# A change to a kernel

A Trainium2 kernel in Tile. Each change is traced through the code before it is run; then its result is given, and at the end why.

## The inputs

From the reference program:

~~~python
D_MODEL = 1024
BATCH = 1
SEQ = 256
DEPTH = 1
HEAD_DIM = 64
MOBA_HEADS = 8
MOBA_WIDTH = MOBA_HEADS * HEAD_DIM
MOBA_BLOCK = 256
MOBA_TOPK = 3
MOBA_Q_CHUNK = 16
DIFF_HEADS = 4
DIFF_QK_DIM = HEAD_DIM
DIFF_V_DIM = 2 * HEAD_DIM
DIFF_WIDTH = DIFF_HEADS * DIFF_V_DIM
MIX_WIDTH = MOBA_WIDTH + DIFF_WIDTH
IN_SPLITS = (MOBA_WIDTH, MOBA_WIDTH, MOBA_WIDTH,
             DIFF_HEADS * 2 * DIFF_QK_DIM, DIFF_HEADS * 2 * DIFF_QK_DIM, DIFF_WIDTH)
IN_COLS = sum(IN_SPLITS)
ATTN_Q_BLOCK = 128
ROPE_THETA = 10000.0
EPS = 1e-6
NEG_INF = -1e30
PEER_HEADS = 8
PEER_NKEYS = 128
PEER_EXPERTS = PEER_NKEYS * PEER_NKEYS
PEER_DK = 256
PEER_HALF = PEER_DK // 2
PEER_TOPK = 16
PEER_TOK_CHUNK = 128
kernel_name = "hymba_moba_diffattn_peer_layer"
_drawn_inputs = setup_inputs
def setup_inputs(seed: int = 0) -> dict:
    key = jax.random.key(seed)
    ks = jax.random.split(key, 20)
    f32 = jnp.float32
    def nrm(k, shape, scale):
        return jax.random.normal(k, shape, f32) * scale
    def gain(k, shape):
        return 1.0 + 0.01 * jax.random.normal(k, shape, f32)
    L = DEPTH
    return {
        "x": jax.random.normal(ks[0], (BATCH, SEQ, D_MODEL), f32),
        "attn_norm": gain(ks[1], (L, D_MODEL)),
        "w_in": nrm(ks[2], (L, D_MODEL, IN_COLS), D_MODEL ** -0.5),
        "q_norm_moba": gain(ks[3], (L, HEAD_DIM)),
        "k_norm_moba": gain(ks[4], (L, HEAD_DIM)),
        "q_norm_diff": gain(ks[5], (L, 2, DIFF_QK_DIM)),
        "k_norm_diff": gain(ks[6], (L, 2, DIFF_QK_DIM)),
        "lambda_q1": nrm(ks[7], (L, DIFF_QK_DIM), 0.1),
        "lambda_k1": nrm(ks[8], (L, DIFF_QK_DIM), 0.1),
        "lambda_q2": nrm(ks[9], (L, DIFF_QK_DIM), 0.1),
        "lambda_k2": nrm(ks[10], (L, DIFF_QK_DIM), 0.1),
        "moba_out_gain": gain(ks[11], (L, MOBA_HEADS, HEAD_DIM)),
        "diff_out_gain": gain(ks[12], (L, DIFF_HEADS, DIFF_V_DIM)),
        "w_out": nrm(ks[13], (L, MIX_WIDTH, D_MODEL), MIX_WIDTH ** -0.5),
        "ffn_norm": gain(ks[14], (L, D_MODEL)),
        "peer_query": nrm(ks[15], (L, D_MODEL, PEER_HEADS * PEER_DK), D_MODEL ** -0.5),
        "peer_sub_keys": nrm(ks[16], (L, PEER_HEADS, 2, PEER_NKEYS, PEER_HALF), PEER_HALF ** -0.5),
        "peer_down": nrm(ks[17], (L, PEER_EXPERTS, D_MODEL), D_MODEL ** -0.5),
        "peer_up": nrm(ks[18], (L, PEER_EXPERTS, D_MODEL), (PEER_HEADS * PEER_TOPK) ** -0.5),
    }
def setup_inputs(seed=0):
    import zlib
    import numpy as np
    out = dict(_drawn_inputs(seed))
    spreads = {}
    factors = {'attn_norm': 4.422,
     'q_norm_moba': 8.0,
     'k_norm_moba': 8.0,
     'q_norm_diff': 8.0,
     'k_norm_diff': 8.0,
     'lambda_k1': 29.152,
     'lambda_q2': 26.11,
     'lambda_k2': 38.515,
     'moba_out_gain': 50.525,
     'diff_out_gain': 64.0,
     'ffn_norm': 64.0,
     'lambda_q1': 8.0}
    for name, (base, spread) in spreads.items():
        noise = np.random.default_rng([zlib.crc32(name.encode()), seed]).standard_normal(out[name].shape)
        drawn = base * np.exp(spread * noise) if base else spread * noise
        out[name] = __import__('jax').numpy.asarray(drawn.astype(out[name].dtype))
    for name, factor in factors.items():
        out[name] = (out[name] * factor).astype(out[name].dtype)
    return out
~~~

## The kernel

This version passes the check below. Lines that stand in the diff are not repeated here, as marked.

~~~python
import math
from contextlib import ExitStack
import numpy as np
import concourse.bass as bass
import concourse.tile as tile
from concourse import mybir
from concourse._compat import with_exitstack
FT = mybir.dt.float32
BF = mybir.dt.bfloat16
I32 = mybir.dt.int32
U32 = mybir.dt.uint32
AF = mybir.ActivationFunctionType
OP = mybir.AluOpType
AX = mybir.AxisListType
PSUM = bass.MemoryType.PSUM
P = 128
T = 256
NT = 2
D = 1024
KC = D // P
HD = 64
EPS = 1e-6
NKEY = 128
TOPK = 16
PH = 8
# ... lines 26 to 47 stand in the diff
        hs = []
        for hf in range(2):
            w = wts.tile([P, KC // 2, 512], FT, name="w")
# ... lines 51 to 87 stand in the diff
        V.tensor_scalar(v, ssq, 1.0 / mean, EPS, op0=OP.mult, op1=OP.add)
        V.tensor_scalar(dst.bitcast(I32), v.bitcast(I32), 1, None, op0=OP.arith_shift_right)
        V.tensor_scalar(dst.bitcast(I32), dst.bitcast(I32), -1, 0x5F3759DF, op0=OP.mult, op1=OP.add)
        for _ in range(3):
            V.tensor_tensor(a, dst, v, op=OP.mult)
            V.scalar_tensor_tensor(a, a, -0.5, dst, op0=OP.mult, op1=OP.mult)
# ... lines 94 to 195 stand in the diff
                V.tensor_reduce(m, pss[par], axis=AX.X, op=OP.max)
                V.tensor_scalar(m, m, -scale, None, op0=OP.mult)
                for j in range(hb):
                    hd = b0 + 2 * j + par
                    S.activation(ex[:, hd], pss[par][:, j], AF.Exp, scale=scale, bias=mx[:, hd:hd + 1],
                                 accum_out=z[:, hd:hd + 1])
        rz = small.tile([P, 8], FT, name="rz")
        V.reciprocal(rz, z)
        if grp == DIFF:
            cf = small.tile([P, 4], FT, name="cf")
            rzv = rz.rearrange("p (h m) -> p h m", m=2)
            V.tensor_scalar(cf, rzv[:, :, 1], nlam, None, op0=OP.mult)
            for h in range(4):
# ... lines 209 to 234 stand in the diff
            S.copy(o, po)
            V.tensor_scalar(sq, o, 2.0 ** 67, -2.0 ** 67, op0=OP.min, op1=OP.max)
            S.activation(sq, sq, AF.Square, scale=2.0 ** -8)
            V.tensor_reduce(ss, sq, axis=AX.X, op=OP.add)
            fin = small.tile([P, nm], FT, name="fin")
            V.tensor_scalar(fin, ss, 2.0 ** 112, None, op0=OP.is_lt)
            V.tensor_scalar(ss, ss, 2.0 ** 112, None, op0=OP.min)
            rsqrt(rs, ss, nm, dv * 2.0 ** -16)
            V.tensor_tensor(rs, rs, fin, op=OP.mult)
        else:
            V.tensor_tensor(o, po, bc(rz, dv), op=OP.mult)
            S.activation(sq, o, AF.Square)
            V.tensor_reduce(ss, sq, axis=AX.X, op=OP.add)
            rsqrt(rs, ss, nm, dv)
        c0 = 512 * (1 - grp)
# ... lines 250 to 396 stand in the diff
    import concourse.bacc as bacc
    from concourse.bass_utils import run_bass_kernel_spmd
    f = lambda a: np.asarray(a)
    x2d = f(x)[0]
    order = [3, 4, 0, 1, 5, 2]
    win = f(w_in)[0].reshape(KC, P, 6, 512).transpose(2, 1, 0, 3)[order]
    wout = f(w_out)[0].reshape(KC, P, 2, 512).transpose(2, 1, 0, 3)
# ... lines 404 to 409 stand in the diff
    og = np.concatenate([f(moba_out_gain).reshape(-1), f(diff_out_gain).reshape(-1)])
    inv = 1.0 / (np.float32(10000.0) ** (np.arange(0, HD, 2, dtype=np.float32) / np.float32(HD)))
    ang = np.arange(T, dtype=np.float32)[:, None] * inv[None, :].astype(np.float32)
# ... lines 413 to 418 stand in the diff
        ("an", f(attn_norm)[0].reshape(KC, P).T),
        ("fn", f(ffn_norm)[0]),
        ("win", win),
        ("qkg", qkg),
        ("lam", lam),
        ("og", og),
        ("wout", wout),
# ... lines 426 to 432 stand in the diff
    for name, a in ins:
# ... lines 434 to 441 stand in the diff
~~~

## The check

Each version is built for the chip and then run in the instruction-level simulator with its race detector on. The run must end, and the outputs must be finite and agree with the reference within bounds. A version can fail by a data race, a semaphore race, a deadlock, NaN or inf, wrong values, a read of memory that it has not written, or a refusal by the build. The simulator fills memory that was never written with NaN and refuses most reads of bytes that still belong to an earlier tile. Tile gives a tile its slot at its first write; tiles of one tag take their slots in the order in which the code first writes them, while other ready work may be reordered; a deadlock over slots is found when the kernel is built.

## Change 1, to the kernel above

~~~diff
--- before.py
+++ after.py
@@ -26,22 +26,35 @@
 NSEL = PH * TOPK
 NEG = -1e30
 LAM0 = 0.8 - 0.6 * math.exp(-0.3 * 0)
-NPAIR = [16, 8, 5, 4, 3, 2, 2, 2] + [1] * 8
-NCAND = sum(NPAIR)
-SB = 2
+PAIRS = [(a, b) for a in range(TOPK) for b in range(TOPK) if (a + 1) * (b + 1) <= TOPK]
+NCAND = len(PAIRS)
+RUNS = ((0, 1, 0, 8), (1, 1, 0, 4), (2, 1, 0, 2), (3, 1, 0, 2), (4, 4, 0, 1),
+        (0, 1, 8, 8), (1, 1, 4, 4), (2, 1, 2, 3), (3, 1, 2, 2), (4, 1, 1, 2), (5, 3, 1, 1), (8, 8, 0, 1))
+NHALF = 20
+SEGS = ((0, 1, 16), (1, 1, 8), (2, 1, 5), (3, 1, 4), (4, 1, 3), (5, 1, 2), (6, 1, 2), (7, 1, 2), (8, 8, 1))
+GT = 104
+ST = T - GT
+T0D = P - GT
+RING = 5
+TRING = 4
+LAG = 16
+H_R, S_R, H_G, S_G = 2, 2, 1, 1
 @with_exitstack
 def hymba_peer_kernel(ctx, tc, xT_d, x_d, an_d, fn_d, win_d, qkg_d, lam_d, og_d, wout_d,
-                      wq_d, sk_d, uv_d, rope_d, out_d):
+                      wq_d, sk_d, uv_d, dn_d, rope_d, iop_d, outa_d, outb_d):
     nc = tc.nc
     V, S, G, PE = nc.vector, nc.scalar, nc.gpsimd, nc.tensor
+    ctx.enter_context(tc.manual_schedule())
+    left, right = ExitStack(), ExitStack()
     const = ctx.enter_context(tc.tile_pool(name="const", bufs=1))
     small = ctx.enter_context(tc.tile_pool(name="small", bufs=3))
-    work = ctx.enter_context(tc.tile_pool(name="work", bufs=2))
-    one = ctx.enter_context(tc.tile_pool(name="one", bufs=1))
-    wts = ctx.enter_context(tc.tile_pool(name="wts", bufs=4))
-    gat = ctx.enter_context(tc.tile_pool(name="gat", bufs=5))
-    psA = ctx.enter_context(tc.tile_pool(name="psA", bufs=4, space=PSUM))
-    psB = ctx.enter_context(tc.tile_pool(name="psB", bufs=4, space=PSUM))
+    psA = ctx.enter_context(tc.tile_pool(name="psA", bufs=5, space=PSUM))
+    psP = ExitStack()
+    psB = psP.enter_context(tc.tile_pool(name="psB", bufs=3, space=PSUM))
+    wts = left.enter_context(tc.tile_pool(name="wts", bufs=6))
+    rt1 = left.enter_context(tc.tile_pool(name="rt1", bufs=1))
+    att = right.enter_context(tc.tile_pool(name="att", bufs=1, side="right"))
+    aw = right.enter_context(tc.tile_pool(name="aw", bufs=2, side="right"))
     def bcast(dst, src, n):
         nc.scalar.dma_start(dst, bass.AP(tensor=src.tensor, offset=src.offset, ap=[[0, P], [1, n]]))
     def load_w(src):
@@ -51,37 +64,36 @@
             nc.sync.dma_start(w, src[:, hf * 4:hf * 4 + 4])
             hs.append(w)
         return lambda k: hs[k // 4][:, k % 4]
-    xT, x_sb = [], []
-    for tt in range(NT):
-        t = const.tile([P, KC, P], FT, name=f"xT{tt}")
-        xT.append(t)
-        t = const.tile([P, D], FT, name=f"x{tt}")
-        x_sb.append(t)
+    def ps():
+        return psA.tile([P, 512], FT, name="psA")
+    xT = [att.tile([P, KC, P], FT, name=f"xT{t}") for t in range(NT)]
+    x2 = [const.tile([P, D], FT, name=f"x{t}", tag=f"x{t}") for t in range(NT)]
+    an = att.tile([P, KC], FT, name="an")
     nc.scalar.dma_start(xT[0], xT_d[0])
-    an = const.tile([P, KC], FT, name="an")
     nc.scalar.dma_start(an, an_d)
-    nc.scalar.dma_start(x_sb[0], x_d[0:P])
-    rope = one.tile([P, NT, 2, HD], FT, name="rope")
+    nc.scalar.dma_start(x2[0], x_d[0:P])
+    nc.scalar.dma_start(xT[1], xT_d[1])
+    nc.scalar.dma_start(x2[1], x_d[P:])
+    rope = att.tile([P, NT, 2, HD], FT, name="rope")
     nc.scalar.dma_start(rope, rope_d)
-    qkg = one.tile([P, 2, 6, HD], FT, name="qkg")
+    qkg = att.tile([P, 2, 6, HD], FT, name="qkg")
     bcast(qkg, qkg_d, 2 * 6 * HD)
-    lamt = one.tile([P, 4, HD], FT, name="lamt")
+    lamt = att.tile([P, 4, HD], FT, name="lamt")
     bcast(lamt, lam_d, 4 * HD)
-    og = const.tile([P, D], FT, name="og")
+    og = att.tile([P, D], FT, name="og")
     bcast(og, og_d, D)
-    fn = const.tile([P, D], FT, name="fn")
+    fn = att.tile([P, D], FT, name="fn")
     bcast(fn, fn_d, D)
-    sk = const.tile([P, 2 * PH, NKEY], FT, name="sk")
-    ij = one.tile([P, P], I32, name="ij")
+    ij = att.tile([P, P], I32, name="ij")
     G.iota(ij, pattern=[[1, P]], base=0, channel_multiplier=-1)
     ident = const.tile([P, P], FT, name="ident")
     V.tensor_scalar(ident, ij, 0.0, None, op0=OP.is_equal)
-    identb = const.tile([P, P], BF, name="identb")
+    identb = att.tile([P, P], BF, name="identb")
     V.tensor_scalar(identb, ij, 0.0, None, op0=OP.is_equal)
-    maskb = const.tile([P, P], BF, name="maskb")
+    maskb = att.tile([P, P], BF, name="maskb")
     V.tensor_scalar(maskb, ij, 0.0, NEG, op0=OP.is_gt, op1=OP.mult)
-    iota50 = const.tile([P, NCAND], FT, name="iota50")
-    G.iota(iota50, pattern=[[1, NCAND]], base=0, channel_multiplier=0, allow_small_or_imprecise_dtypes=True)
+    iota = const.tile([P, NKEY], FT, name="iota")
+    G.iota(iota, pattern=[[1, NKEY]], base=0, channel_multiplier=0, allow_small_or_imprecise_dtypes=True)
     def rsqrt(dst, ssq, n, mean):
         v = small.tile([P, n], FT, name="rs_v")
         a = small.tile([P, n], FT, name="rs_a")
@@ -94,102 +106,100 @@
             V.scalar_tensor_tensor(dst, a, 1.5, dst, op0=OP.add, op1=OP.mult)
     def bc(t, n):
         return t[:, :, None].to_broadcast([P, t.shape[1], n])
+    r1 = []
+    for tt in range(NT):
+        junk = aw.tile([P, D], FT, name="junk", tag="ex")
+        ss = small.tile([P, 1], FT, name="ss1")
+        S.activation(junk, x2[tt], AF.Square, accum_out=ss)
+        r = att.tile([P, 1], FT, name=f"r1_{tt}")
+        V.tensor_tensor(xT[tt], xT[tt], bc(an, P), op=OP.mult)
+        rsqrt(r, ss, 1, D)
+        r1.append(r)
     ropeC, ropeS = [], []
     for tt in range(NT):
-        c = const.tile([P, 6, HD], FT, name=f"rC{tt}")
-        s = const.tile([P, 6, HD], FT, name=f"rS{tt}")
+        c = att.tile([P, 6, HD], FT, name=f"rC{tt}")
+        s = att.tile([P, 6, HD], FT, name=f"rS{tt}")
         G.tensor_tensor(c, qkg[:, 0], rope[:, tt, 0, None, :].to_broadcast([P, 6, HD]), op=OP.mult)
         G.tensor_tensor(s, qkg[:, 1], rope[:, tt, 1, None, :].to_broadcast([P, 6, HD]), op=OP.mult)
         ropeC.append(c)
         ropeS.append(s)
-    le = small.tile([P, 2], FT, name="le")
-    lj = one.tile([P, HD], FT, name="lj")
+    le = att.tile([P, 2], FT, name="le")
+    lj = att.tile([P, HD], FT, name="lj")
     for m in range(2):
         V.scalar_tensor_tensor(lj, lamt[:, 2 * m], 1.0, lamt[:, 2 * m + 1], op0=OP.mult, op1=OP.mult,
                                accum_out=le[:, m:m + 1])
     S.activation(le, le, AF.Exp)
-    nlam = const.tile([P, 1], FT, name="nlam")
+    nlam = att.tile([P, 1], FT, name="nlam")
     V.tensor_tensor(nlam, le[:, 1:2], le[:, 0:1], op=OP.subtract)
     V.tensor_scalar(nlam, nlam, -LAM0, None, op0=OP.add)
     V.tensor_scalar(og[:, 512:], og[:, 512:], 1.0 - LAM0, None, op0=OP.mult)
-    kTs, vals = {}, {}
     scale = HD ** -0.5
     DIFF, MOBA = 0, 1
-    def norm_in(tt):
-        if tt:
-            nc.scalar.dma_start(xT[tt], xT_d[tt])
-            nc.scalar.dma_start(x_sb[tt], x_d[tt * P:(tt + 1) * P])
-        junk = one.tile([P, D], FT, name="junk")
-        ss = small.tile([P, 1], FT, name="ss1")
-        S.activation(junk, x_sb[tt], AF.Square, accum_out=ss)
-        r = const.tile([P, 1], FT, name=f"r1_{tt}")
-        rsqrt(r, ss, 1, D)
-        V.tensor_tensor(xT[tt], xT[tt], bc(an, P), op=OP.mult)
-        return r
-    def proj(tt, ci, r1):
-        w = load_w(win_d[ci])
-        ps = psA.tile([P, 512], FT, name="psA")
+    GRP = {0: (2, 2), 1: (4, 2), 2: (0, 1), 3: (1, 1)}
+    W, qk, vals, pend, soft, outs, mixT = {}, {}, {}, {}, {}, {}, {}
+    def proj(ci, tt):
+        if tt == 0:
+            W[ci] = load_w(win_d[ci])
+        p = psB.tile([P, 512], FT, name="psB")
         for k in range(KC):
-            PE.matmul(ps, lhsT=xT[tt][:, k], rhs=w(k), start=(k == 0), stop=(k == KC - 1))
+            PE.matmul(p, lhsT=xT[tt][:, k], rhs=W[ci](k), start=(k == 0), stop=(k == KC - 1))
         if ci >= 4:
-            v = const.tile([P, 512], FT, name=f"v{ci}_{tt}")
-            S.activation(v, ps, AF.Copy, scale=r1)
+            v = att.tile([P, 512], FT, name=f"v{ci}_{tt}")
+            S.activation(v, p, AF.Copy, scale=r1[tt])
             vals[ci - 4, tt] = v
-            return None
-        pr = work.tile([P, 8, HD], FT, name="pr")
-        S.activation(pr.rearrange("p h d -> p (h d)"), ps, AF.Copy, scale=r1)
-        sq = work.tile([P, 8, HD], FT, name="sq")
-        S.activation(sq.rearrange("p h d -> p (h d)"), ps, AF.Square, scale=r1)
+            return
+        pr = aw.tile([P, 8, HD], FT, name="pr")
+        S.activation(pr.rearrange("p h d -> p (h d)"), p, AF.Copy, scale=r1[tt])
+        sq = aw.tile([P, 8, HD], FT, name="sq")
+        S.activation(sq.rearrange("p h d -> p (h d)"), p, AF.Square, scale=r1[tt])
         ss = small.tile([P, 8], FT, name="ssq")
         V.tensor_reduce(ss, sq, axis=AX.X, op=OP.add)
         rs = small.tile([P, 8], FT, name="rsq")
         rsqrt(rs, ss, 8, HD)
-        g0, n = ((2, 2), (4, 2), (0, 1), (1, 1))[ci]
-        prv = pr.rearrange("p (h m) d -> p h m d", m=n)
-        o = work.tile([P, 8, HD], FT, name="qo")
-        t = work.tile([P, 8, HD], FT, name="qt")
-        ov = o.rearrange("p (h m) d -> p h m d", m=n)
-        tv = t.rearrange("p (h m) d -> p h m d", m=n)
+        g0, n = GRP[ci]
         nh = 8 // n
+        o = aw.tile([P, 8, HD], FT, name="qo")
+        t = aw.tile([P, 8, HD], FT, name="qt")
+        prv, ov, tv = (a.rearrange("p (h m) d -> p h m d", m=n) for a in (pr, o, t))
         for m in range(n):
-            C, S_ = ropeC[tt], ropeS[tt]
-            V.tensor_tensor(ov[:, :, m], prv[:, :, m], C[:, None, g0 + m, :].to_broadcast([P, nh, HD]), op=OP.mult)
             for hf in range(2):
                 a = slice(hf * 32, hf * 32 + 32)
                 b = slice(32 - hf * 32, 64 - hf * 32)
                 G.tensor_tensor(tv[:, :, m, a], prv[:, :, m, b],
-                                S_[:, None, g0 + m, a].to_broadcast([P, nh, 32]), op=OP.mult)
-        V.tensor_tensor(o, o, t, op=OP.add)
+                                ropeS[tt][:, None, g0 + m, a].to_broadcast([P, nh, 32]), op=OP.mult)
+            V.tensor_tensor(ov[:, :, m], prv[:, :, m],
+                            ropeC[tt][:, None, g0 + m, :].to_broadcast([P, nh, HD]), op=OP.mult)
+        G.tensor_tensor(o, o, t, op=OP.add)
         V.tensor_tensor(o, o, bc(rs, HD), op=OP.mult)
-        pt = psA.tile([P, 4, P], FT, name="psA")
-        of = o.rearrange("p h d -> p (h d)")
+        pend[ci, tt] = o
+    def turn(ci, tt):
+        of = pend.pop((ci, tt)).rearrange("p h d -> p (h d)")
+        pt = ps().rearrange("p (a b) -> p a b", b=P)
         for b in range(4):
             PE.transpose(pt[:, b], of[:, b * P:(b + 1) * P], ident)
-        if ci % 2:
-            qk = const.tile([P, 4, P], FT, name=f"kT{ci}_{tt}")
-            kTs[ci // 2, tt] = qk
-        else:
-            qk = one.tile([P, 4, P], FT, name=f"qT{ci}")
-        S.copy(qk, pt)
-        return qk
-    def scores(tt, grp, qT):
+        q = att.tile([P, 4, P], FT, name=f"qk{ci}_{tt}")
+        S.copy(q, pt)
+        qk[ci, tt] = q
+    def scores(tt, grp):
+        cq = 2 * grp
+        qT = qk[cq, tt]
         nk = (tt + 1) * P
         hb = 512 // nk
-        ex = one.tile([P, 8, nk], FT, name="ex")
+        ex = aw.tile([P, 8, nk], FT, name="ex")
         mx = small.tile([P, 8], FT, name="mx")
         z = small.tile([P, 8], FT, name="z")
         for b0 in range(0, 8, 2 * hb):
-            pss = [psA.tile([P, hb, nk], FT, name="psA") for _ in range(2)]
+            pss = [ps().rearrange("p (a b) -> p a b", b=nk) for _ in range(2)]
             for j in range(hb):
                 for par in range(2):
                     hd = b0 + 2 * j + par
-                    ps = pss[par]
+                    p = pss[par]
                     rows = slice(64 * par, 64 * par + 64)
                     if tt:
-                        PE.matmul(ps[:, j, :P], lhsT=qT[rows, hd // 2], rhs=kTs[grp, 0][rows, hd // 2],
+                        PE.matmul(p[:, j, :P], lhsT=qT[rows, hd // 2], rhs=qk[cq + 1, 0][rows, hd // 2],
                                   start=True, stop=True)
-                    PE.matmul(ps[:, j, tt * P:], lhsT=identb, rhs=maskb, start=True, stop=False)
-                    PE.matmul(ps[:, j, tt * P:], lhsT=qT[rows, hd // 2], rhs=kTs[grp, tt][rows, hd // 2],
+                    PE.matmul(p[:, j, tt * P:], lhsT=identb, rhs=maskb, start=True, stop=False)
+                    PE.matmul(p[:, j, tt * P:], lhsT=qT[rows, hd // 2], rhs=qk[cq + 1, tt][rows, hd // 2],
                               start=False, stop=True)
             for par in range(2):
                 m = mx[:, b0 + par:b0 + 2 * hb:2]
@@ -209,26 +219,30 @@
                 V.tensor_scalar(ex[:, 2 * h], ex[:, 2 * h], rz[:, 2 * h:2 * h + 1], None, op0=OP.mult)
                 V.scalar_tensor_tensor(ex[:, 2 * h], ex[:, 2 * h + 1], cf[:, h:h + 1], ex[:, 2 * h],
                                        op0=OP.mult, op1=OP.add)
+        soft[tt, grp] = ex, rz
+    def probsT(tt, grp):
+        ex, rz = soft.pop((tt, grp))
         nm, step = (4, 2) if grp == DIFF else (8, 1)
         nb = tt + 1
         blocks = [(h, kb) for h in range(nm) for kb in range(nb)]
-        pT = one.tile([P, nm * nb, P], FT, name="pT")
+        pT = att.tile([P, nm * nb, P], FT, name="pT", tag="pT")
         for i0 in range(0, len(blocks), 4):
-            pt = psA.tile([P, 4, P], FT, name="psA")
+            pt = ps().rearrange("p (a b) -> p a b", b=P)
             for j, (h, kb) in enumerate(blocks[i0:i0 + 4]):
                 PE.transpose(pt[:, j], ex[:, h * step, kb * P:(kb + 1) * P], ident)
             S.copy(pT[:, i0:i0 + 4], pt)
-        return pT, rz
-    def attend(tt, grp, pT, rz):
+        soft[tt, grp] = pT, rz
+    def attend(tt, grp):
+        pT, rz = soft.pop((tt, grp))
         nm, dv = (4, 128) if grp == DIFF else (8, 64)
         nb = tt + 1
-        po = psA.tile([P, nm, dv], FT, name="psA")
+        po = ps().rearrange("p (a b) -> p a b", b=dv)
         for h in range(nm):
             for kb in range(nb):
                 PE.matmul(po[:, h], lhsT=pT[:, h * nb + kb],
                           rhs=vals[grp, kb][:, h * dv:(h + 1) * dv], start=(kb == 0), stop=(kb == nb - 1))
-        o = work.tile([P, nm, dv], FT, name="ao", tag="qo")
-        sq = work.tile([P, nm, dv], FT, name="sq")
+        o = aw.tile([P, nm, dv], FT, name="ao", tag="qo")
+        sq = aw.tile([P, nm, dv], FT, name="sq")
         ss = small.tile([P, nm], FT, name="ssq")
         rs = small.tile([P, nm], FT, name="rsq")
         if grp == DIFF:
@@ -250,147 +264,344 @@
         V.tensor_tensor(o, o, bc(rs, dv), op=OP.mult)
         of = o.rearrange("p h d -> p (h d)")
         V.tensor_tensor(of, of, og[:, c0:c0 + 512], op=OP.mult)
-        pt = psA.tile([P, 4, P], FT, name="psA")
+        outs[tt, grp] = of
+    def mixturn(tt, grp):
+        of = outs.pop((tt, grp))
+        pt = ps().rearrange("p (a b) -> p a b", b=P)
         for b in range(4):
             PE.transpose(pt[:, b], of[:, b * P:(b + 1) * P], ident)
-        mt = one.tile([P, 4, P], FT, name=f"mT{grp}")
+        mt = att.tile([P, 4, P], FT, name=f"mT{grp}_{tt}")
         S.copy(mt, pt)
-        return mt
-    def mix(tt, mtd, mtm):
-        x2t = x_sb[tt]
+        mixT[tt, grp] = mt
+    wops = {}
+    def wout(tt, grp):
         for n in range(2):
-            wo = load_w(wout_d[n])
-            ps = psA.tile([P, 512], FT, name="psA")
-            for i, k in enumerate((0, 1, 2, 3, 4, 5, 6, 7)):
-                PE.matmul(ps, lhsT=(mtm[:, k] if k < 4 else mtd[:, k - 4]), rhs=wo(k),
-                          start=(i == 0), stop=(i == KC - 1))
-            V.tensor_tensor(x2t[:, n * 512:(n + 1) * 512], ps, x2t[:, n * 512:(n + 1) * 512], op=OP.add)
-        junk = one.tile([P, D], FT, name="junk")
+            if (tt, grp) == (0, MOBA):
+                W["o", n] = load_w(wout_d[n])
+            if grp == MOBA:
+                wops[tt, n] = psB.tile([P, 512], FT, name="psB") if 2 * tt + n < 3 else ps()
+            for i in range(4):
+                k = i + 4 * (1 - grp)
+                PE.matmul(wops[tt, n], lhsT=mixT[tt, grp][:, i], rhs=W["o", n](k),
+                          start=(k == 0), stop=(k == KC - 1))
+    xn, xnT = {}, {}
+    xnTd = const.tile([P, KC, ST], FT, name="xnTd")
+    x2T = const.tile([P, KC, ST], FT, name="x2T")
+    def resid(tt):
+        for n in range(2):
+            c = slice(n * 512, (n + 1) * 512)
+            V.tensor_tensor(x2[tt][:, c], wops.pop((tt, n)), x2[tt][:, c], op=OP.add)
+        junk = aw.tile([P, D], FT, name="junk", tag="ex")
         ss = small.tile([P, 1], FT, name="ss1")
-        S.activation(junk, x2t, AF.Square, accum_out=ss)
+        S.activation(junk, x2[tt], AF.Square, accum_out=ss)
         r = small.tile([P, 1], FT, name="r2")
         rsqrt(r, ss, 1, D)
-        xt = const.tile([P, D], FT, name=f"xn{tt}")
-        V.scalar_tensor_tensor(xt, x2t, r, fn, op0=OP.mult, op1=OP.mult)
-        xnT = xT[tt]
+        xn[tt] = (const if tt == 0 else att).tile([P, D], FT, name=f"xn{tt}")
+        V.scalar_tensor_tensor(xn[tt], x2[tt], r, fn, op0=OP.mult, op1=OP.mult)
+    def turnx(tt):
+        if tt == 0:
+            dst = rt1.tile([P, KC, P], FT, name="xnT0")
+        else:
+            dst = xnTd[:, :, T0D:]
+        xnT[tt] = dst
         for c0 in range(0, KC, 4):
-            pt = psA.tile([P, 4, P], FT, name="psA")
+            pt = ps().rearrange("p (a b) -> p a b", b=P)
             for b in range(4):
-                PE.transpose(pt[:, b], xt[:, (c0 + b) * P:(c0 + b + 1) * P], ident)
-            S.copy(xnT[:, c0:c0 + 4], pt)
-        return xt, xnT
-    eid, gate = [], []
-    for tt in range(NT):
-        e = const.tile([P, NSEL], I32, name=f"eid{tt}")
-        g = const.tile([P, NSEL], FT, name=f"gate{tt}")
-        eid.append(e)
-        gate.append(g)
-    def route(tt, c4, xnT):
-        w = load_w(wq_d[c4])
-        sc = work.tile([P, 4, NKEY], FT, name="sc")
-        qs = work.tile([P, 4, P], FT, name="qs")
-        ps = psB.tile([P, 4, P], FT, name="psB")
+                PE.transpose(pt[:, b], xn[tt][:, (c0 + b) * P:(c0 + b + 1) * P], ident)
+            S.copy(dst[:, c0:c0 + 4], pt)
+            if tt == 0 and T0D:
+                V.tensor_copy(xnTd[:, c0:c0 + 4, :T0D], dst[:, c0:c0 + 4, GT:])
+    def turnx2(tt):
+        for c0 in range(0, KC, 4):
+            pt = ps().rearrange("p (a b) -> p a b", b=P)
+            for b in range(4):
+                PE.transpose(pt[:, b], x2[tt][:, (c0 + b) * P:(c0 + b + 1) * P], ident)
+            if tt:
+                S.copy(x2T[:, c0:c0 + 4, T0D:], pt)
+            else:
+                S.copy(x2T[:, c0:c0 + 4, :T0D], pt[:, :, GT:])
+    A, B = 0, 1
+    proj(2, A)
+    proj(2, B)
+    turn(2, A)
+    proj(3, A)
+    turn(2, B)
+    proj(3, B)
+    turn(3, A)
+    proj(5, A)
+    turn(3, B)
+    scores(A, MOBA)
+    proj(5, B)
+    probsT(A, MOBA)
+    scores(B, MOBA)
+    proj(0, A)
+    attend(A, MOBA)
+    probsT(B, MOBA)
+    proj(0, B)
+    turn(0, A)
+    attend(B, MOBA)
+    mixturn(A, MOBA)
+    proj(1, A)
+    turn(0, B)
+    mixturn(B, MOBA)
+    proj(1, B)
+    turn(1, A)
+    proj(4, A)
+    turn(1, B)
+    scores(A, DIFF)
+    proj(4, B)
+    scores(B, DIFF)
+    probsT(A, DIFF)
+    attend(A, DIFF)
+    wout(A, MOBA)
+    probsT(B, DIFF)
+    attend(B, DIFF)
+    wout(B, MOBA)
+    mixturn(A, DIFF)
+    wout(A, DIFF)
+    resid(A)
+    mixturn(B, DIFF)
+    wout(B, DIFF)
+    resid(B)
+    turnx(A)
+    turnx(B)
+    turnx2(B)
+    turnx2(A)
+    right.close()
+    psP.close()
+    right = ctx
+    gat = ctx.enter_context(tc.tile_pool(name="gat", bufs=RING, side="right"))
+    tab = ctx.enter_context(tc.tile_pool(name="tab", bufs=TRING, side="right"))
+    hp = ctx.enter_context(tc.tile_pool(name="hp", bufs=LAG + 2, side="right"))
+    wp = ctx.enter_context(tc.tile_pool(name="wp", bufs=3, side="right"))
+    ctx.enter_context(left)
+    rt = left.enter_context(tc.tile_pool(name="rt", bufs=2))
+    iop = rt1.tile([P, NCAND], FT, name="iop")
+    bcast(iop, iop_d, NCAND)
+    sk = rt1.tile([P, 2 * PH, NKEY], FT, name="sk")
+    nc.scalar.dma_start(sk, sk_d)
+    eid = const.tile([P, NSEL], I32, name="eid")
+    gate = [const.tile([P, NSEL], FT, name=f"gate{t}") for t in range(NT)]
+    ef = [const.tile([P, NSEL], FT, name=f"ef{t}") for t in range(NT)]
+    qs, scs, rs1 = {}, {}, {}
+    def query(tt, c4):
+        if tt == 0:
+            W["q", c4] = load_w(wq_d[c4])
+        w = W["q", c4]
+        q = rt.tile([P, 4, P], FT, name="qs")
+        p = ps().rearrange("p (a b) -> p a b", b=P)
         for c in range(4):
             for k in range(KC):
-                PE.matmul(ps[:, c], lhsT=w(k)[:, c * P:(c + 1) * P], rhs=xnT[:, k], start=(k == 0), stop=(k == KC - 1))
-        S.copy(qs, ps)
-        ps = psB.tile([P, 4, NKEY], FT, name="psB")
+                PE.matmul(p[:, c], lhsT=w(k)[:, c * P:(c + 1) * P], rhs=xnT[tt][:, k], start=(k == 0), stop=(k == KC - 1))
+        S.copy(q, p)
+        qs[tt, c4] = q
+    def keys(tt, c4):
+        sc = rt.tile([P, 4, NKEY], FT, name="sc")
+        p = ps().rearrange("p (a b) -> p a b", b=NKEY)
+        q = qs.pop((tt, c4))
         for c in range(4):
-            PE.matmul(ps[:, c], lhsT=qs[:, c], rhs=sk[:, c4 * 4 + c], start=True, stop=True)
-        S.copy(sc, ps)
-        ts_ = work.tile([P, 2, 2, TOPK], FT, name="tops")
-        ti = work.tile([P, 2, 2, TOPK], U32, name="topi")
+            PE.matmul(p[:, c], lhsT=q[:, c], rhs=sk[:, c4 * 4 + c], start=True, stop=True)
+        S.copy(sc, p)
+        scs[tt, c4] = sc
+    def sums(eng, dst, src, runs):
+        o = 0
+        for a0, na, b0, nb in runs:
+            d = dst[:, :, o:o + na * nb]
+            if na == 1:
+                eng.tensor_tensor(d, src[:, :, 1, b0:b0 + nb], src[:, :, 0, a0:a0 + 1].to_broadcast([P, 2, nb]), op=OP.add)
+            else:
+                eng.tensor_tensor(d, src[:, :, 0, a0:a0 + na], src[:, :, 1, b0:b0 + 1].to_broadcast([P, 2, na]), op=OP.add)
+            o += na * nb
+    def route1(tt, c4):
+        sc = scs.pop((tt, c4))
+        ts_ = rt.tile([P, 2, 2, TOPK], FT, name="tops")
+        ti = rt.tile([P, 2, 2, TOPK], U32, name="topi")
         for h in range(2):
             for m in range(2):
                 s_ = sc[:, 2 * h + m]
                 V.max(ts_[:, h, m, :8], s_)
                 V.max_index(ti[:, h, m, :8], ts_[:, h, m, :8], s_)
-                s2 = work.tile([P, NKEY], FT, name="s2")
+                s2 = rt.tile([P, NKEY], FT, name="s2")
                 V.match_replace(s2, ts_[:, h, m, :8], s_, -3.0e38)
                 V.max(ts_[:, h, m, 8:], s2)
                 V.max_index(ti[:, h, m, 8:], ts_[:, h, m, 8:], s2)
-        tf = work.tile([P, 2, 2, TOPK], FT, name="tf")
+        tf = rt.tile([P, 2, 2, TOPK], FT, name="tf")
         V.tensor_copy(tf, ti)
         V.tensor_scalar(tf[:, :, 0], tf[:, :, 0], float(NKEY), None, op0=OP.mult)
-        cs = work.tile([P, 2, NCAND], FT, name="cs")
-        ci = work.tile([P, 2, NCAND], FT, name="ci")
-        for dst, src in ((cs, ts_), (ci, tf)):
-            o = 0
-            for a0, na, nb in ((0, 1, 16), (1, 1, 8), (2, 1, 5), (3, 1, 4), (4, 1, 3), (5, 1, 2), (6, 1, 2),
-                               (7, 1, 2), (8, 8, 1)):
-                d = dst[:, :, o:o + na * nb]
-                if na == 1:
-                    V.tensor_tensor(d, src[:, :, 1, :nb], src[:, :, 0, a0:a0 + 1].to_broadcast([P, 2, nb]), op=OP.add)
-                else:
-                    V.tensor_tensor(d, src[:, :, 0, a0:a0 + na], src[:, :, 1, 0:1].to_broadcast([P, 2, na]), op=OP.add)
-                o += na * nb
-        best = work.tile([P, 2, TOPK], FT, name="best")
-        pos = work.tile([P, 2, TOPK], U32, name="pos")
+        cs = rt.tile([P, 2, NCAND], FT, name="cs")
+        ci = rt.tile([P, 2, NCAND], FT, name="ci")
+        sums(G, ci, tf, RUNS)
+        sums(V, cs, ts_, [(a0, na, 0, nb) for a0, na, nb in SEGS])
+        best = rt.tile([P, 2, TOPK], FT, name="best")
+        pos = rt.tile([P, 2, TOPK], U32, name="pos")
         for h in range(2):
             V.max(best[:, h, :8], cs[:, h])
             V.max_index(pos[:, h, :8], best[:, h, :8], cs[:, h])
-            s3 = work.tile([P, NCAND], FT, name="s3")
+            s3 = rt.tile([P, NCAND], FT, name="s3")
             V.match_replace(s3, best[:, h, :8], cs[:, h], -3.0e38)
             V.max(best[:, h, 8:], s3)
             V.max_index(pos[:, h, 8:], best[:, h, 8:], s3)
-        posf = work.tile([P, 2, TOPK], FT, name="posf")
+        posf = rt.tile([P, 2, TOPK], FT, name="posf")
         V.tensor_copy(posf, pos)
-        ef = work.tile([P, 2, TOPK], FT, name="ef")
-        s4 = work.tile([P, NCAND], FT, name="s4")
+        hits = []
+        for k0, n in ((0, NHALF), (8, NCAND)):
+            e = rt.tile([P, 2, 8, n], FT, name=f"hit{k0}")
+            V.tensor_tensor(e, iop[:, None, None, :n].to_broadcast([P, 2, 8, n]),
+                            posf[:, :, k0:k0 + 8, None].to_broadcast([P, 2, 8, n]), op=OP.is_equal)
+            for h in range(2):
+                G.tensor_tensor(e[:, h], e[:, h], ci[:, h, None, :n].to_broadcast([P, 8, n]), op=OP.mult)
+            hits.append(e)
         c0 = c4 * 2 * TOPK
-        for h in range(2):
-            for k in range(TOPK):
-                V.scalar_tensor_tensor(s4, iota50, posf[:, h, k:k + 1], ci[:, h], op0=OP.is_equal, op1=OP.mult,
-                                       accum_out=ef[:, h, k:k + 1])
-            V.tensor_copy(eid[tt][:, c0 + h * TOPK:c0 + (h + 1) * TOPK], ef[:, h])
         g = gate[tt][:, c0:c0 + 2 * TOPK].rearrange("p (h k) -> p h k", h=2)
         V.tensor_tensor(g, best, best[:, :, 0:1].to_broadcast([P, 2, TOPK]), op=OP.subtract)
         S.activation(g, g, AF.Exp)
+        rs1[tt, c4] = hits, g
+    def route2(tt, c4):
+        hits, g = rs1.pop((tt, c4))
+        c0 = c4 * 2 * TOPK
+        fv = ef[tt][:, c0:c0 + 2 * TOPK].rearrange("p (h k) -> p h k", h=2)
+        for i, e in enumerate(hits):
+            V.tensor_reduce(fv[:, :, 8 * i:8 * i + 8], e, axis=AX.X, op=OP.add)
+        if tt == 0:
+            V.tensor_copy(eid[:, c0:c0 + 2 * TOPK], ef[tt][:, c0:c0 + 2 * TOPK])
         gz = small.tile([P, 2], FT, name="gz")
         V.tensor_reduce(gz, g, axis=AX.X, op=OP.add)
         V.reciprocal(gz, gz)
         V.tensor_tensor(g, g, bc(gz, TOPK), op=OP.mult)
-    def experts(tt, k0, k1, xt):
-        for k0 in range(k0, k1, SB):
-            uvs = []
-            hd_ = small.tile([P, SB], FT, name="hdot")
-            for j in range(SB):
-                uv = gat.tile([P, 2 * D], FT, name="uv")
-                uvs.append(uv)
-                G.indirect_dma_start(out=uv, out_offset=None, in_=uv_d,
-                                     in_offset=bass.IndirectOffsetOnAxis(ap=eid[tt][:, k0 + j:k0 + j + 1], axis=0))
-                V.scalar_tensor_tensor(uv[:, :D], uv[:, :D], 1.0, xt, op0=OP.mult, op1=OP.mult,
-                                       accum_out=hd_[:, j:j + 1])
-            wv = small.tile([P, SB], FT, name="wv")
-            S.activation(wv, hd_, AF.Gelu)
-            V.tensor_tensor(wv, wv, gate[tt][:, k0:k0 + SB], op=OP.mult)
-            for j in range(SB):
-                V.scalar_tensor_tensor(x_sb[tt], uvs[j][:, D:], wv[:, j:j + 1], x_sb[tt], op0=OP.mult, op1=OP.add)
-    def front(tt):
-        r1 = norm_in(tt)
-        mq = proj(tt, 2, r1)
-        mk = proj(tt, 3, r1)
-        pm = scores(tt, MOBA, mq)
-        dq = proj(tt, 0, r1)
-        proj(tt, 5, r1)
-        mtm = attend(tt, MOBA, *pm)
-        proj(tt, 1, r1)
-        pd = scores(tt, DIFF, dq)
-        proj(tt, 4, r1)
-        mtd = attend(tt, DIFF, *pd)
-        if tt == 0:
-            nc.sync.dma_start(sk, sk_d)
-        return mix(tt, mtd, mtm)
-    xt0, xnT0 = front(0)
-    for c4 in range(4):
-        route(0, c4, xnT0)
-        experts(0, c4 * 32, c4 * 32 + 32, xt0)
-    nc.sync.dma_start(out_d[0:P], x_sb[0])
-    xt1, xnT1 = front(1)
-    for c4 in range(4):
-        route(1, c4, xnT1)
-        experts(1, c4 * 32, c4 * 32 + 32, xt1)
-    nc.sync.dma_start(out_d[P:], x_sb[1])
+    accP = const.tile([P, D], FT, name="accP", tag="x1")
+    rows, dots = {}, {}
+    def issue(k):
+        if k < NSEL:
+            rows[k] = gat.tile([P, 2 * D], FT, name="uv")
+            G.indirect_dma_start(out=rows[k][:GT], out_offset=None, in_=uv_d,
+                                 in_offset=bass.IndirectOffsetOnAxis(ap=eid[:GT, k:k + 1], axis=0))
+    def finish(k):
+        uv, h = rows.pop(k), dots.pop(k)
+        w = small.tile([P, 1], FT, name="wv")
+        V.tensor_tensor(w[:GT], h[:GT], gate[0][:GT, k:k + 1], op=OP.mult)
+        if k % 2 == 0:
+            V.scalar_tensor_tensor(x2[0][:GT], uv[:GT, D:], w[:GT], x2[0][:GT], op0=OP.mult, op1=OP.add)
+        elif k == 1:
+            S.activation(accP[:GT], uv[:GT, D:], AF.Copy, scale=w[:GT])
+        else:
+            S.activation(uv[:GT, D:], uv[:GT, D:], AF.Copy, scale=w[:GT])
+            G.tensor_tensor(accP[:GT], accP[:GT], uv[:GT, D:], op=OP.add)
+        issue(k + RING)
+    def slots():
+        for k in range(RING):
+            issue(k)
+        for k in range(NSEL):
+            if k:
+                finish(k - 1)
+            h = small.tile([P, 1], FT, name="hdot")
+            V.scalar_tensor_tensor(rows[k][:GT, :D], rows[k][:GT, :D], 1.0, xn[0][:GT], op0=OP.mult, op1=OP.mult,
+                                   accum_out=h[:GT])
+            S.activation(h[:GT], h[:GT], AF.Gelu)
+            dots[k] = h
+            yield k
+        finish(NSEL - 1)
+        V.tensor_tensor(x2[0][:GT], x2[0][:GT], accP[:GT], op=OP.add)
+        nc.scalar.dma_start(outa_d, x2[0][:GT])
+        while True:
+            yield NSEL
+    slot = slots()
+    done = [0]
+    def gather(n):
+        for _ in range(n):
+            next(slot)
+            done[0] += 1
+    hid, nh = {}, [0]
+    def hidden(n):
+        for _ in range(n):
+            j = nh[0]
+            if j >= NKEY or len(hid) > LAG:
+                return
+            nh[0] += 1
+            w = tab.tile([P, KC, P], FT, name="dn")
+            nc.sync.dma_start(w, dn_d[j])
+            p = ps()
+            for k in range(KC):
+                PE.matmul(p[:, :ST], lhsT=w[:, k], rhs=xnTd[:, k], start=(k == 0), stop=(k == KC - 1))
+            h = hp.tile([P, ST], FT, name="h")
+            S.activation(h, p[:, :ST], AF.Gelu)
+            hid[j] = h
+    order = [(tt, c4) for c4 in range(4) for tt in range(NT)]
+    query(*order[0])
+    for n, o in enumerate(order):
+        if n + 1 < len(order):
+            query(*order[n + 1])
+        keys(*o)
+        route1(*o)
+        if n == 0:
+            route2(*o)
+        elif n > 1:
+            route2(*order[n - 1])
+        hidden(H_R)
+        if n:
+            gather(S_R)
+    route2(*order[-1])
+    left.close()
+    gp = ctx.enter_context(tc.tile_pool(name="gp", bufs=1))
+    oh = ctx.enter_context(tc.tile_pool(name="oh", bufs=2))
+    lists = []
+    for tt in (1, 0):
+        ei = gp.tile([P, NSEL], I32, name="ei")
+        li = gp.tile([P, 2, NSEL], I32, name="li")
+        lf = gp.tile([P, 2, NSEL], FT, name="lf")
+        V.tensor_copy(ei, ef[tt])
+        V.tensor_scalar(li[:, 0], ei, 7, None, op0=OP.arith_shift_right)
+        V.tensor_scalar(li[:, 1], ei, 127, None, op0=OP.bitwise_and)
+        V.tensor_copy(lf, li)
+        lt = const.tile([P, 3, P], FT, name=f"lt{tt}")
+        p = ps().rearrange("p (a b) -> p a b", b=P)
+        for m in range(3):
+            PE.transpose(p[:, m], lf[:, m] if m < 2 else gate[tt], ident)
+        S.copy(lt, p[:, :3])
+        lists.append(lt)
+    psO = ctx.enter_context(tc.tile_pool(name="psO", bufs=1, space=PSUM))
+    Gt = gp.tile([P, NKEY, ST], FT, name="Gt")
+    cols = [(0, T0D + t, t) for t in range(P)] + [(1, t, GT + t) for t in range(T0D)]
+    for q in range(0, ST, 4):
+        a = oh.tile([P, 4, NKEY], FT, name="oa")
+        b = oh.tile([P, 4, NKEY], FT, name="ob")
+        l, c0, t0 = cols[q]
+        V.tensor_tensor(a, iota[:, None, :].to_broadcast([P, 4, NKEY]),
+                        lists[l][:, 0, t0:t0 + 4, None].to_broadcast([P, 4, NKEY]), op=OP.is_equal)
+        p = ps().rearrange("p (a b) -> p a b", b=NKEY)
+        for i in range(4):
+            V.tensor_scalar(b[:, i], iota, lists[l][:, 1, t0 + i:t0 + i + 1], lists[l][:, 2, t0 + i:t0 + i + 1],
+                            op0=OP.is_equal, op1=OP.mult)
+            PE.matmul(p[:, i], lhsT=a[:, i], rhs=b[:, i], start=True, stop=True)
+        S.copy(Gt[:, :, c0:c0 + 4].rearrange("p j t -> p t j"), p)
+        if q % 16 == 12:
+            hidden(H_G)
+        if q % 8 == 4:
+            gather(S_G)
+    acc = [psO.tile([P, 512], FT, name=f"acc{b}") for b in range(3)]
+    wq_ = {}
+    def weigh(j):
+        if j < NKEY:
+            w = wp.tile([P, ST], FT, name="w")
+            V.tensor_tensor(w, hid.pop(j), Gt[:, j], op=OP.mult)
+            wq_[j] = w
+    s0 = done[0]
+    weigh(0)
+    weigh(1)
+    for j in range(NKEY):
+        hidden(1)
+        u = tab.tile([P, D], FT, name="up")
+        nc.sync.dma_start(u, uv_d.rearrange("(i j) d -> j i d", j=NKEY)[j, :, D:])
+        w = wq_.pop(j)
+        for c in range(KC):
+            PE.matmul(acc[c // 3][:, (c % 3) * ST:(c % 3 + 1) * ST], lhsT=u[:, c * P:(c + 1) * P], rhs=w,
+                      start=(j == 0 and c % 3 == 0), stop=(j == NKEY - 1 and c in (2, 5, 7)))
+        weigh(j + 2)
+        gather((j + 1) * (NSEL + 1 - s0) // NKEY + s0 - done[0])
+    for b in range(3):
+        n = min(3, KC - 3 * b)
+        o = x2T[:, 3 * b:3 * b + n]
+        V.tensor_tensor(o, acc[b][:, :n * ST].rearrange("p (c t) -> p c t", t=ST), o, op=OP.add)
+        nc.sync.dma_start(outb_d[:, 3 * b:3 * b + n], o)
 def kernel(x, attn_norm, w_in, q_norm_moba, k_norm_moba, q_norm_diff, k_norm_diff,
            lambda_q1, lambda_k1, lambda_q2, lambda_k2, moba_out_gain, diff_out_gain,
            w_out, ffn_norm, peer_query, peer_sub_keys, peer_down, peer_up):
@@ -404,6 +615,7 @@
     wq = f(peer_query)[0].reshape(KC, P, 4, 512).transpose(2, 1, 0, 3)
     sk = f(peer_sub_keys)[0].reshape(2 * PH, NKEY, 128).transpose(2, 0, 1)
     uv = np.concatenate([f(peer_down)[0], f(peer_up)[0]], axis=1)
+    dn = f(peer_down)[0].reshape(NKEY, NKEY, KC, P).transpose(1, 3, 2, 0)
     qkg = np.concatenate([f(q_norm_moba), f(k_norm_moba), f(q_norm_diff)[0], f(k_norm_diff)[0]], axis=0)
     qkg = np.stack([qkg, np.concatenate([qkg[:, 32:], qkg[:, :32]], axis=1)])
     lam = np.concatenate([f(lambda_q1), f(lambda_k1), f(lambda_q2), f(lambda_k2)], axis=0)
@@ -413,6 +625,9 @@
     cos, sin = np.cos(ang).astype(np.float32), np.sin(ang).astype(np.float32)
     rope = np.stack([np.concatenate([cos, cos], 1), np.concatenate([-sin, sin], 1)], axis=1)
     rope = rope.reshape(NT, P, 2, HD).transpose(1, 0, 2, 3)
+    flat = {p: i for i, p in enumerate(PAIRS)}
+    iop = np.array([flat[a, b] for a0, na, b0, nb in RUNS for a in range(a0, a0 + na) for b in range(b0, b0 + nb)],
+                   np.float32)
     ins = [
         ("xT", x2d.T.reshape(KC, P, NT, P).transpose(2, 1, 0, 3)),
         ("x", x2d),
@@ -426,7 +641,9 @@
         ("wq", wq),
         ("sk", sk),
         ("uv", uv),
+        ("dn", dn),
         ("rope", rope),
+        ("iop", iop),
     ]
     nc = bacc.Bacc("TRN2", target_bir_lowering=False, num_devices=1)
     arrays, args = {}, []
@@ -434,8 +651,10 @@
         a = np.ascontiguousarray(a)
         arrays[f"in_{name}_dram"] = a
         args.append(nc.dram_tensor(f"in_{name}_dram", a.shape, mybir.dt.from_np(a.dtype), kind="ExternalInput").ap())
-    args.append(nc.dram_tensor("out_0_dram", (T, D), FT, kind="ExternalOutput").ap())
+    args.append(nc.dram_tensor("out_0_dram", (GT, D), FT, kind="ExternalOutput").ap())
+    args.append(nc.dram_tensor("out_1_dram", (P, KC, ST), FT, kind="ExternalOutput").ap())
     with tile.TileContext(nc) as tc:
         hymba_peer_kernel(tc, *args)
     r = run_bass_kernel_spmd(nc, [arrays], core_ids=[0])
-    return r.results[0]["out_0_dram"].reshape(1, T, D)
+    top, rest = r.results[0]["out_0_dram"], r.results[0]["out_1_dram"]
+    return np.concatenate([top, rest.transpose(2, 1, 0).reshape(ST, D)], axis=0).reshape(1, T, D)
~~~

### Trace

1. Hunks in order.
 - Constants: RUNS, SEGS, NHALF=20, GT=104, ST=152, T0D=24, RING=5, LAG=16.
 - Pools: `manual_schedule`; left `wts` (6), `rt1`; right `att`, `aw` (2); PSUM psA 5 + psB 3.
 - Loads move to `att`; `x0`/`x1` stay in `const`.
 - `proj`/`turn`/`scores`/`probsT`/`attend`/`mixturn`/`wout` are split and reordered by an explicit list.
 - `resid`, `turnx`, `turnx2` fill `xnTd` and `x2T`.
 - Second phase: `gat`, `tab`, `hp`, `wp`, `rt`; routing through `iop` and two hit tiles.
 - Tokens 0..103 use gathers; 104..255 go densely over all experts with `Gt` and three `acc` banks.
 - Host: `dn`, `iop`, two outputs.

2. SBUF, bytes per partition. `const`: 512+512+8192+4864+4864+4096+512+1024+1024+3072 = 28672; `small` about 1.4 K.
 - First phase adds wts 49152, rt1 about 12.5 K, att about 74.2 K and aw 2·16384: about 199 K.
 - Second: gat 40960, tab 2 tags·4·4096 = 32768, hp 18·608 = 10944, wp 1824, wts, rt1, rt about 22.5 K: about 201 K.
 - Third: Gt 77824 with lists 80384, oh 8192, and the right pools: about 205 K.
 - The Trainium skill puts usable space near 208 KiB = 212992, so each phase fits with more than 7 K spare. PSUM is 5+3 banks in both halves, since `psP.close()` precedes `psO`.

3. Does a closed pool still have a reader? `right.close()` follows `turnx2(A)`. Later reads are `x2`, `xn[0]`, `xnTd`, `x2T`, `ident`, `iota` (const) and `xnT[0]` (rt1). `xn[1]` is in att, but only `turnx(B)` reads it. After `left.close()`, `ef`, `gate` and `lists` are const; of the SBUF pools the dense loop uses only const, small, gat, tab, hp, wp and gp. No stale read.

4. Tag `qo`, two slots, shared by `proj` and by `attend` (`tag="qo"`). Does the list hold three? `proj(0, A)` takes one, `attend(A, MOBA)` the other; `proj(0, B)` writes a third before `turn(0, A)` appears.
 - VectorE blocks at `V.tensor_tensor(ov[:, :, m], ...)`. TensorE's next work is the `proj(0, B)` matmuls, which need a psB slot and W[0], then `turn(0, A)`.
 - Those transposes need the finished first tile, whose last VectorE write is earlier, and a psA bank. ScalarE's two reads of `p` need pr and sq slots, whose readers are also earlier. The transposes run and the slot returns.

5. The pattern recurs. `attend(B, MOBA)` needs the `attend(A, MOBA)` slot, freed by `mixturn(A, MOBA)`: TensorE reaches it after filling `po`, with four other psA banks. `proj(1, A)` needs the `proj(0, B)` slot, freed by `turn(0, B)`, and TensorE passes `proj(1, A)` without that new tile. `proj(1, B)` follows `mixturn(B, MOBA)`. Every wait ends on a queue that can advance, so engine order contains no cycle. Strict whole-program allocation would object here, but the printed lines do not show that `manual_schedule` does that.

6. Other first-phase tags. `ex`: two live at most, as `scores(B, DIFF)` comes before `probsT(A, DIFF)` but after both MOBA tiles were consumed. `pT`, one slot: each `attend` precedes the next `probsT`. `rz`: two of three. `w`: six halves; ci=0 reuses ci=2's halves, finished by `proj(2, B)`; wout holds four. psB holds wops (0,0), (0,1), (1,0), while (1,1) takes a psA bank and outlives only two mixturn banks.

7. Producers before readers: `scores(B, MOBA)` needs qk[3, B], made by `turn(3, B)`; `attend(A, MOBA)` needs vals from ci=5; DIFF needs ci=0, 1, 4. All precede. `wout` starts with k=0 in MOBA and stops with k=7 in DIFF, one bank for each.

8. Routing. The first five RUNS give 8+4+2+2+4 = 20 = NHALF, exactly the pairs with (a+1)(b+1) ≤ 8; a top-eight sum cannot lie outside them. The rest give 8+4+3+2+2+3+8 = 30; total 50. `cs` is in SEGS order and `iop` maps each RUNS place to that flat number, so the equality picks the right id from `ci`.
 - `rt` slots: `route1(n)` comes after `route2(n-2)`, so two hit tiles suffice.

9. Gathers. The first `next(slot)` is at n=1, after `route2(*order[0])` filled eid columns 0..31. Fourteen steps in routing issue up to row 17, within 31. `issue(k + RING)` follows the last use of row k, so five slots rotate. Even rows go to `x2[0]`, odd to `accP`, first written whole over `[:GT]` at k==1; x1's readers are earlier. The dense phase adds 19 steps, s0=33; at j=127 the target is 96+33 = 129, including the final sum and store.

10. Dense layout. `dn[j]` is [d, kc, i], making hid[j][i, t]. `lists[0]` is tile 1, columns 24..151; `lists[1]` covers tokens 104..127 in columns 0..23; groups of four never straddle 128. `a` over i times `b` over j with gate gives Gt[i, j, t]. `u` holds rows i of the fixed j, and the result lands as [d, kc, t], which the host transposes back.

11. `hid`: 16 after routing, 17 at most by the `len(hid) > LAG` guard; two pops, then j=17 takes the 18th slot and j=18 reuses hid 0's after `weigh(0)`. hidden stays ahead until 128. `wp` holds at most three.

12. Three column groups share an `acc` bank with start only at j==0 and c%3==0. Does that lose a partial sum? 3·152 = 456 columns fit; the Trainium skill states that one start clears the whole bank's written bits and that later writes without it overwrite where clear, then add. That start is the first matmul in the bank, on disjoint columns. Sums are right, and VectorE reads after the last.

13. Operands: GpSimd touches only SBUF; pointer scalars are [P, 1]; shift and mask act on int32 of exact ids.

14. Forecast: a pass. The riskiest new access is the third `qo` tile in `proj(0, B)`, closed by `PE.transpose(pt[:, b], of[...], ident)` of `turn(0, A)`, which does not need it. A build deadlock there is the main remaining doubt.

Verdict before the run: it passes the check (chance of passing: 75 in 100).

### Result

The version passed the check.

## Why change 1 passed

A near version deadlocked:

~~~text
DeadlockException: Deadlock detected!
Tile h_2862 (needed by I-2863, InstActivation from kernel.py::526) is waiting for a slot of tag 'h' (without tag= or offset=, a tile's tag is its name) of pool 'hp' (bufs=18); all of that tag's slots are held by h_1360, h_1373, h_1510, h_1523, h_1695, h_1708, h_1872, h_1885, h_2045, h_2058, h_2223, h_2236, h_2396, h_2409, h_2535, h_2548, h_2690, h_2776.
Tile dn_3281 (needed by I-3282, InstDMACopy from kernel.py::521) is waiting for a slot of tag 'dn' (without tag= or offset=, a tile's tag is its name) of pool 'tab' (bufs=4); all of that tag's slots are held by dn_2937, dn_3023, dn_3109, dn_3195.
[cut]
~~~

From that version to this one:

~~~diff
--- before.py
+++ after.py
@@ -515,5 +515,5 @@
         for _ in range(n):
             j = nh[0]
-            if j >= NKEY:
+            if j >= NKEY or len(hid) > LAG:
                 return
             nh[0] += 1
@@ -595,5 +595,5 @@
         for c in range(KC):
             PE.matmul(acc[c // 3][:, (c % 3) * ST:(c % 3 + 1) * ST], lhsT=u[:, c * P:(c + 1) * P], rhs=w,
-                      start=(j == 0 and c % 3 == 0), stop=(j == NKEY - 1))
+                      start=(j == 0 and c % 3 == 0), stop=(j == NKEY - 1 and c in (2, 5, 7)))
         weigh(j + 2)
         gather((j + 1) * (NSEL + 1 - s0) // NKEY + s0 - done[0])
~~~

The easiest break was the `hp` pool: LAG + 2 = 18 slots for `h`, released only when `weigh` multiplies the tile with `Gt[:, j]`. Routing makes 8 × `hidden(H_R)` = 16 tiles. The `Gt` loop calls `hidden(H_G)` nine more times (q = 12, 28, ..., 140), before any `weigh`.

Without a guard, 25 tiles would be asked of 18 slots. The message names this: 18 holders, the last two likely from q = 12 and q = 28, and `h_2862`, the 19th, needed by `I-2863`, an InstActivation, and waiting for a slot. That activation precedes the remaining `S.copy(Gt[:, :, c0:c0 + 4]...)` in ScalarE's program order. The first release, `weigh(0)`, needs those copies, so the wait closes on itself. The wait on `dn` is likely a consequence: later hidden tiles cannot be computed.

`if j >= NKEY or len(hid) > LAG: return` stops at 17 live tiles. The loop finishes, `weigh(0)` and `weigh(1)` pop two, and j = 17 takes the eighteenth slot. The rule comes from the code and the message: a tile may not wait for a slot whose release needs work that stands behind the waiting write in its engine's fixed order.

The altered `stop` argument also differs, but the message says nothing of it; its effect alone was not run.

On a chip. No chip run of this version is shown, and a pass in the simulator leaves that open.

The trace in hindsight. The forecast was right. Step 11 decided it: 16 tiles after routing, 17 under the guard, and j = 18 reusing hid 0's slot all recount correctly. It did not spell out the cycle through `Gt`, and step 14 placed the main risk at `qo` instead of `hp`.

Step 12 is false in "Three column groups share an `acc` bank" for `acc[2]`: with KC = 8 it holds two, c = 6 and 7, or 304 columns. Its conclusion stands.

The space sums, the 14 and 19 gather steps, the 20 + 30 candidates and the final 129 recount correctly.

Step 5 left the behaviour of `manual_schedule` open, which is not printed. The pass settles that this order builds without deadlock.

To carry over. When work is produced ahead inside a loop whose results its consumer needs, count every producer call before the first release against the pool's `bufs`. Check that a guard stops production before a slot wait lands ahead of the instructions that lead to that release.
